# A change to a kernel

A Trainium2 kernel in raw Bass for eight cores. Each change is traced through the code before it is run; then its result is given, and at the end why.

## The reference

~~~python
import jax, jax.numpy as jnp
from jax import lax
import numpy as np
D_MODEL = 1024
BATCH = 2
SEQ = 8192
DEPTH = 2
N_META = 16
CONV_WIDTH = 3
N_HEADS = 16
HEAD_DIM = 64
N_KV_HEADS = 4
Q_PER_KV = N_HEADS // N_KV_HEADS
WINDOW = 128
BLOCK = 128
ROPE_THETA = 10000.0
N_GROUPS = 4
EXPERTS_PER_GROUP = 8
N_EXPERTS = N_GROUPS * EXPERTS_PER_GROUP
TOP_K = 2
D_EXPERT = 256
N_A_LAYERS = DEPTH // 2
N_B_LAYERS = DEPTH - N_A_LAYERS
NORM_EPS = 1e-5
NEG_INF = -1e30
kernel_name = "yoco_shortconv_swa_sink_hier_moe"
def rms_norm(x, g):
    xf = x.astype(jnp.float32)
    y = xf * lax.rsqrt(jnp.mean(xf * xf, axis=-1, keepdims=True) + NORM_EPS)
    return (y * g.astype(jnp.float32)).astype(x.dtype)
def rope(x, pos):
    half = HEAD_DIM // 2
    inv_freq = ROPE_THETA ** (-jnp.arange(half, dtype=jnp.float32) / half)
    ang = pos.astype(jnp.float32)[:, None] * inv_freq[None, :]
    cos = jnp.cos(ang)[None, :, None, :]
    sin = jnp.sin(ang)[None, :, None, :]
    xf = x.astype(jnp.float32)
    x1, x2 = xf[..., :half], xf[..., half:]
    out = jnp.concatenate([x1 * cos - x2 * sin, x2 * cos + x1 * sin], axis=-1)
    return out.astype(x.dtype)
def short_conv_mixer(xn, w_in, conv_w, w_out):
    gate_b, gate_c, v = jnp.split(xn @ w_in, 3, axis=-1)
    u = gate_c * v
    L = u.shape[1]
    up = jnp.pad(u, ((0, 0), (CONV_WIDTH - 1, 0), (0, 0)))
    conv = up[:, 0:L] * conv_w[0]
    for i in range(1, CONV_WIDTH):
        conv = conv + up[:, i:i + L] * conv_w[i]
    return (gate_b * conv) @ w_out
def _to_blocks(t, pad):
    widths = [(0, 0), (pad, 0)] + [(0, 0)] * (t.ndim - 2)
    t = jnp.pad(t, widths)
    return t.reshape((t.shape[0], t.shape[1] // BLOCK, BLOCK) + t.shape[2:])
def _band(tb):
    widths = [(0, 0), (1, 0)] + [(0, 0)] * (tb.ndim - 2)
    prev = jnp.pad(tb[:, :-1], widths)
    return jnp.concatenate([prev, tb], axis=2)
def shared_kv(h, kv_norm_g, w_kv, pos):
    B, L, _ = h.shape
    pad = (-L) % BLOCK
    k, v = jnp.split(rms_norm(h, kv_norm_g) @ w_kv, 2, axis=-1)
    k = rope(k.reshape(B, L, N_KV_HEADS, HEAD_DIM), pos)
    v = v.reshape(B, L, N_KV_HEADS, HEAD_DIM)
    return _band(_to_blocks(k, pad)), _band(_to_blocks(v, pad))
def sliding_window_attention(xn, w_q, w_o, sinks, k_band, v_band, pos):
    B, L, _ = xn.shape
    pad = (-L) % BLOCK
    n_blk = (L + pad) // BLOCK
    q = rope((xn @ w_q).reshape(B, L, N_HEADS, HEAD_DIM), pos)
    q = _to_blocks(q, pad).reshape(B, n_blk, BLOCK, N_KV_HEADS, Q_PER_KV, HEAD_DIM)
    s = jnp.einsum('bnqkgd,bnjkd->bnkgqj', q, k_band,
                   preferred_element_type=jnp.float32) * (HEAD_DIM ** -0.5)
    qi = jnp.arange(BLOCK)[:, None]
    kj = jnp.arange(2 * BLOCK)[None, :]
    diff = qi - kj + BLOCK
    band = (diff >= 0) & (diff < WINDOW)
    kpos = (jnp.arange(n_blk)[:, None] - 1) * BLOCK + kj - pad
    valid = band[None] & (kpos >= 0)[:, None, :]
    s = jnp.where(valid[None, :, None, None], s, NEG_INF)
    sink = jnp.broadcast_to(
        sinks.astype(jnp.float32).reshape(1, 1, N_KV_HEADS, Q_PER_KV, 1, 1),
        s.shape[:-1] + (1,))
    p = jax.nn.softmax(jnp.concatenate([s, sink], axis=-1), axis=-1)[..., :-1]
    o = jnp.einsum('bnkgqj,bnjkd->bnqkgd', p.astype(v_band.dtype), v_band)
    o = o.reshape(B, n_blk * BLOCK, N_HEADS * HEAD_DIM)[:, pad:]
    return o @ w_o
def hierarchical_moe(xn, rg_w, rg_b, re_w, re_b, w_gate, w_up, w_down):
    shape = xn.shape
    t = xn.reshape(-1, shape[-1])
    T = t.shape[0]
    g_logits = (t @ rg_w + rg_b).astype(jnp.float32)
    g_idx = jnp.argmax(g_logits, axis=-1)
    g_w = jnp.take_along_axis(jax.nn.softmax(g_logits, axis=-1), g_idx[:, None], axis=-1)
    e_logits = (t @ re_w + re_b).astype(jnp.float32).reshape(T, N_GROUPS, EXPERTS_PER_GROUP)
    e_sel = jnp.take_along_axis(e_logits, g_idx[:, None, None], axis=1)[:, 0]
    top_v, top_i = lax.top_k(e_sel, TOP_K)
    top_w = jax.nn.softmax(top_v, axis=-1) * g_w
    expert_id = g_idx[:, None] * EXPERTS_PER_GROUP + top_i
    combine = jnp.sum(jax.nn.one_hot(expert_id, N_EXPERTS, dtype=jnp.float32)
                      * top_w[..., None], axis=1).astype(t.dtype)
    out = jnp.zeros_like(t)
    for e in range(N_EXPERTS):
        hdn = jax.nn.silu(t @ w_gate[e]) * (t @ w_up[e])
        out = out + (hdn * combine[:, e:e + 1]) @ w_down[e]
    return out.reshape(shape)
def setup_inputs(seed: int = 0) -> dict:
    key = jax.random.key(seed)
    ks = jax.random.split(key, 21)
    D, F, E, G = D_MODEL, D_EXPERT, N_EXPERTS, N_GROUPS
    nrm = lambda k, s, sc: jax.random.normal(k, s, jnp.float32) * sc
    gain = lambda k, s: 1.0 + 0.02 * jax.random.normal(k, s, jnp.float32)
    return {
        "x": nrm(ks[0], (BATCH, SEQ, D), 1.0),
        "meta_tokens": nrm(ks[1], (N_META, D), 1.0),
        "conv_norm_g": gain(ks[2], (N_A_LAYERS, D)),
        "conv_w_in": nrm(ks[3], (N_A_LAYERS, D, 3 * D), D ** -0.5),
        "conv_w": nrm(ks[4], (N_A_LAYERS, CONV_WIDTH, D), CONV_WIDTH ** -0.5),
        "conv_w_out": nrm(ks[5], (N_A_LAYERS, D, D), D ** -0.5),
        "kv_norm_g": gain(ks[6], (D,)),
        "w_kv": nrm(ks[7], (D, 2 * N_KV_HEADS * HEAD_DIM), D ** -0.5),
        "attn_norm_g": gain(ks[8], (N_B_LAYERS, D)),
        "w_q": nrm(ks[9], (N_B_LAYERS, D, N_HEADS * HEAD_DIM), D ** -0.5),
        "w_o": nrm(ks[10], (N_B_LAYERS, N_HEADS * HEAD_DIM, D), (N_HEADS * HEAD_DIM) ** -0.5),
        "sinks": nrm(ks[11], (N_B_LAYERS, N_HEADS), 0.5),
        "ffn_norm_g": gain(ks[12], (DEPTH, D)),
        "router_group_w": nrm(ks[13], (DEPTH, D, G), D ** -0.5),
        "router_group_b": nrm(ks[14], (DEPTH, G), 0.01),
        "router_expert_w": nrm(ks[15], (DEPTH, D, E), D ** -0.5),
        "router_expert_b": nrm(ks[16], (DEPTH, E), 0.01),
        "w_gate": nrm(ks[17], (DEPTH, E, D, F), D ** -0.5),
        "w_up": nrm(ks[18], (DEPTH, E, D, F), D ** -0.5),
        "w_down": nrm(ks[19], (DEPTH, E, F, D), F ** -0.5),
        "final_norm_g": gain(ks[20], (D,)),
    }
def reference(x, meta_tokens, conv_norm_g, conv_w_in, conv_w, conv_w_out, kv_norm_g, w_kv,
              attn_norm_g, w_q, w_o, sinks, ffn_norm_g, router_group_w, router_group_b,
              router_expert_w, router_expert_b, w_gate, w_up, w_down, final_norm_g):
    B = x.shape[0]
    meta = jnp.broadcast_to(meta_tokens.astype(x.dtype)[None], (B, N_META, x.shape[-1]))
    h = jnp.concatenate([meta, x], axis=1)
    pos = jnp.arange(h.shape[1], dtype=jnp.int32)
    k_band, v_band = None, None
    for layer in range(DEPTH):
        if layer < N_A_LAYERS:
            i = layer
            h = h + short_conv_mixer(rms_norm(h, conv_norm_g[i]), conv_w_in[i], conv_w[i], conv_w_out[i])
        else:
            j = layer - N_A_LAYERS
            if j == 0:
                k_band, v_band = shared_kv(h, kv_norm_g, w_kv, pos)
            h = h + sliding_window_attention(rms_norm(h, attn_norm_g[j]), w_q[j], w_o[j], sinks[j],
                                             k_band, v_band, pos)
        h = h + hierarchical_moe(rms_norm(h, ffn_norm_g[layer]), router_group_w[layer],
                                 router_group_b[layer], router_expert_w[layer], router_expert_b[layer],
                                 w_gate[layer], w_up[layer], w_down[layer])
    h = rms_norm(h, final_norm_g)
    return h[:, N_META:]
~~~

## The kernel

This version passes the check below. Parts that the changes do not touch are left out, as marked.

~~~python
import numpy as np
from contextlib import ExitStack
import concourse.bass as bass
import concourse.mybir as mybir
from concourse.bass_utils import run_bass_kernel_spmd
F32 = mybir.dt.float32
BF16 = mybir.dt.bfloat16
ALU = mybir.AluOpType
AF = mybir.ActivationFunctionType
AX = mybir.AxisListType
I32 = mybir.dt.int32
U16 = mybir.dt.uint16
D = 1024
NCH = 8
# ... lines 15 to 18 left out
TT = HALO + OWN
NKV = TT - 2
NKB = NKV // 128
NE = 32
EPS = 1e-5
TW = 256
CAP = 160
OVROWS = 2048
NSLOT = 32 * CAP + 16 * OVROWS
def n_overflow(T):
    top = -(-(T - CAP) // 128)
    best = 0
    for k in range(1, 33):
        if k * (CAP + 1) > 2 * T:
            break
        best = max(best, min(k + (2 * T - k * (CAP + 1)) // 128, k * top))
    return best
CST = {}
NCST = 0
for _k, _n in (("base", 32), ("rest", 32), ("delta", 32), ("turn", 32), ("w4", 4), ("w32", 32), ("thr", 16), ("j", 40), ("i32", 32), ("one32", 32),
               ("p", 1)):
    CST[_k] = (NCST, _n)
    NCST += _n
NOV = [n_overflow(TT - 2), n_overflow(OWN)]
ALONE = 2
CONV_TILES = [(0, 130)] + [(HALO + TW * k, TW) for k in range(OWN // TW)]
TILES = [[(2, 128)] + [(HALO + TW * k, TW) for k in range(OWN // TW)], [(HALO + TW * k, TW) for k in range(OWN // TW)]]
NT0 = len(CONV_TILES)
class Eng:
    def __init__(self, eng, start):
        self.eng = eng
        self.start = start
        self.seen = {}
    def wait_ge(self, sem, n):
        n += self.start.get(sem.name, 0) if n > 0 else 0
        if n > self.seen.get(sem.name, 0):
# ... lines 55 to 61 stand in the diff
        return nc.dram_tensor(name, list(shape), dt, kind="ExternalInput").ap()
    xT_d = din("xT", [D, TT])
    gains_d = din("gains", [128, 6, 8])
    ident_d = din("ident", [128, 128])
    w_in_d = din("w_in", [8, 128, 3 * D])
    cw_d = din("cw", [128, 8, 3])
    w_out_d = din("w_out", [D, D])
    wk_d = din("wk", [128, 2048])
    wv_d = din("wv", [128, 2048])
    wq_d = din("wq", [128, 8192])
    wo_d = din("wo", [128, 8192])
    sinkrow_d = din("sinkrow", [2, 1024])
    esc_d = din("esc", [128, 2])
    mask_d = din("mask", [128, 256])
    cos_d = din("cos", [128, NKV])
    sin_d = din("sin", [128, NKV])
    kbias_d = din("kbias", [128, 3 * NKB])
    wr_d = din("wr", [2, D, 36])
    rb_d = din("rb", [2, 128, 36])
    wcat_d = [din("wcat%d" % l, [NE * 128, 6144]) for l in range(2)]
    cst_d = din("cst", [128, NCST])
    triu_d = din("triu", [128, 128])
    outT = nc.dram_tensor("outT", [D, OWN], F32, kind="ExternalOutput").ap()
    xs = nc.dram_tensor("xs", [NSLOT, D], U16).ap()
    ys = nc.dram_tensor("ys", [NSLOT, D], I32).ap()
    wb_d = [nc.dram_tensor("wb%d" % l, [NE * 128, 6144], BF16).ap() for l in range(2)]
    with ExitStack() as es:
        made, spare, start = {}, [], {}
        def S(name):
            if name not in made:
                fresh = name.rstrip("0123456789") in SOFT or not spare
                made[name] = es.enter_context(nc.semaphore(name)) if fresh else spare.pop()
            return made[name]
        def retire(names, n):
            for name in names:
                sem = made.pop(name)
# ... lines 98 to 112 left out
        def sb(stack, name, shape, dt):
            nsb[0] += 1
            return stack.enter_context(nc.sbuf_tensor("sb%d_%s" % (nsb[0], name), list(shape), dt))
# ... lines 116 to 120 left out
        ps = es.enter_context(nc.psum_tensor("psb", [128, 4096], F32))
# ... lines 122 to 131 left out
        arena = sb(es, "arena", [128, 4, 6144], BF16)
        flat = arena[:, :, :].rearrange("p a b -> p (a b)")
# ... lines 134 to 152 left out
        SEQS = []
        for l in range(2):
            seq, done = [], 0
            for e in range(NE):
                seq.append(("m", e))
                late, of = e - ALONE + 2, NE - ALONE
                want = (late * NOV[l] + of - 1) // of if late > 0 else 0
                while done < min(want, NOV[l]):
                    seq.append(("o", done))
                    done += 1
            SEQS.append(seq)
# ... lines 164 to 183 left out
        def gm(l, e):
            return e + NE * l
        def go(l, j):
            return j + NOV[0] * l
        nbar = [0]
        def barrier(waits, table=None):
# ... lines 190 to 195 left out
            if table is not None:
                overflow_dve(table)
# ... lines 198 to 202 left out
        def SS_pe(sq, bank, n, lo, hi):
            for c in range(lo, hi):
                mm = nc.tensor.matmul(ph(bank, 0, n), lhsT=onesb[:], rhs=sq[:, c, :n], start=(c == 0), stop=(c == NCH - 1))
            return mm
# ... lines 207 to 266 left out
        def dispatch_pe(l, d, i, B):
# ... lines 268 to 277 left out
            elif i == g["route"]:
# ... lines 279 to 281 left out
                for b in range(nb):
                    for c in range(NCH):
                        pe.wait_ge(S("x32"), 8 * D_ + c + 1)
                        mm = nc.tensor.matmul(ps[:, 3584 + 64 * b:3584 + 64 * b + 36], lhsT=B["x32"][:, c, 128 * b:128 * b + 128], rhs=B["wr"][:, c, :],
                                              start=(c == 0), stop=(c == NCH - 1))
                mm.then_inc(S("logits"), 1)
# ... lines 288 to 293 left out
            elif i == g["place"]:
# ... lines 295 to 301 left out
                for b in range(nb):
                    mm = nc.tensor.matmul(ps[:, base + 64:base + 96], lhsT=ones1[:], rhs=B["selb"][:, b, :], start=(b == 0), stop=(b == nb - 1))
                mm.then_inc(S("place"), 1)
        def rows_pe(l, d, b, B):
            pe.wait_ge(S("xnb"), 2 * tile_id(l, d) + 2)
            pv = ps[:, 3584:4096].bitcast(BF16)
            for c in range(NCH):
                mm = nc.tensor.transpose(out=pv[:, c * 128:(c + 1) * 128], in_=B["xnb"][:, c, 128 * b:128 * b + 128], identity=identb[:])
            mm.then_inc(S("rowsT"), 1)
# ... lines 311 to 413 left out
        def overflow_dve(l):
            J = NOV[l]
            room = arena[:, 3, :].bitcast(F32)
            le, lc = room[:, 800:800 + 32 * J], room[:, 800 + 32 * J:800 + 64 * J]
            O, at = {}, 512
            for k, n in (("nov", 32), ("cum", 32), ("ej", J), ("cp", J), ("bj", J), ("cn", J), ("ri", J), ("iv", J)):
                O[k] = room[:, at:at + n]
                at += n
            O["g"] = room[:, 0:512].rearrange("p (e x) -> p e x", e=32)
            le = le.rearrange("p (j x) -> p j x", j=J)
            lc = lc.rearrange("p (j x) -> p j x", j=J)
            jr = c_j[:, 0:J]
            def V(ins):
                nrv[0] += 1
                ins.then_inc(S("rv"), 1)
                dve.wait_ge(S("rv"), nrv[0])
            jx = lambda ap: ap.unsqueeze(2).to_broadcast([128, J, 32])
            xj = lambda ap: ap.unsqueeze(1).to_broadcast([128, J, 32])
            V(nc.vector.tensor_tensor(out=O["g"], in0=cnt[l][:].unsqueeze(2).to_broadcast([128, 32, 16]),
                                      in1=c_thr.unsqueeze(1).to_broadcast([128, 32, 16]), op=ALU.is_gt))
            V(nc.vector.tensor_reduce(out=O["nov"], in_=O["g"], axis=AX.X, op=ALU.add))
            V(nc.vector.tensor_tensor_scan(out=O["cum"], data0=c_one32, data1=O["nov"], initial=0.0, op0=ALU.mult, op1=ALU.add))
            V(nc.vector.tensor_tensor(out=le, in0=xj(O["cum"]), in1=jx(jr), op=ALU.is_le))
            V(nc.vector.tensor_reduce(out=O["ej"], in_=le, axis=AX.X, op=ALU.add))
            V(nc.vector.tensor_tensor(out=lc, in0=le, in1=xj(O["cum"]), op=ALU.mult))
            V(nc.vector.tensor_reduce(out=O["cp"], in_=lc, axis=AX.X, op=ALU.max))
            V(nc.vector.tensor_tensor(out=O["bj"], in0=jr, in1=O["cp"], op=ALU.subtract))
            V(nc.vector.tensor_tensor(out=le, in0=xj(c_i32), in1=jx(O["ej"]), op=ALU.is_equal))
            V(nc.vector.tensor_tensor(out=lc, in0=le, in1=xj(cnt[l][:]), op=ALU.mult))
            V(nc.vector.tensor_reduce(out=O["cn"], in_=lc, axis=AX.X, op=ALU.add))
            V(nc.vector.tensor_scalar(out=O["ri"], in0=O["bj"], scalar1=128.0, scalar2=c_p, op0=ALU.mult, op1=ALU.add))
            V(nc.vector.scalar_tensor_tensor(out=O["iv"], in0=O["cn"], scalar=-float(CAP), in1=O["ri"], op0=ALU.add, op1=ALU.is_le))
            V(nc.vector.tensor_scalar(out=O["iv"], in0=O["iv"], scalar1=float(1 << 20), scalar2=float(32 * CAP), op0=ALU.mult, op1=ALU.add))
            V(nc.vector.scalar_tensor_tensor(out=O["iv"], in0=O["ej"], scalar=float(OVROWS), in1=O["iv"], op0=ALU.mult, op1=ALU.add))
            V(nc.vector.tensor_tensor(out=O["iv"], in0=O["iv"], in1=O["ri"], op=ALU.add))
            V(nc.vector.tensor_scalar(out=O["ri"], in0=O["ri"], scalar1=-2.0, scalar2=float(-15 * OVROWS - 1), op0=ALU.mult, op1=ALU.add))
            V(nc.vector.scalar_tensor_tensor(out=O["ri"], in0=O["ej"], scalar=16.0, in1=O["ri"], op0=ALU.is_ge, op1=ALU.mult))
            V(nc.vector.tensor_tensor(out=O["iv"], in0=O["iv"], in1=O["ri"], op=ALU.add))
# ... lines 452 to 459 stand in the diff
            nc.gpsimd.dma_start(out=wb_d[l][e * 128:(e + 1) * 128, :], in_=wcat_d[l][e * 128:(e + 1) * 128, :]).then_inc(S("cp%d%d" % (l, i % 4)), 16)
        def load_w(l, e):
            g = gm(l, e)
            nc.gpsimd.dma_start(out=arena[:, g % 3, :], in_=wcat_d[l][e * 128:(e + 1) * 128, :]).then_inc(S("w%d" % (g % 3)), 16)
        def load_copied(l, e):
            g, i = gm(l, e), COPIED[l].index(e)
            sp.wait_ge(S("cp%d%d" % (l, i % 4)), 16 * (i // 4 + 1))
            nc.sync.dma_start(out=arena[:, g % 3, :], in_=wb_d[l][e * 128:(e + 1) * 128, :]).then_inc(S("wc%d" % (g % 3)), 16)
        def weights_at(l, e):
            g = gm(l, e)
            mine = [x for x in range(g + 1) if x % 3 == g % 3 and (x % NE in COPIED[x // NE]) == (e in COPIED[l])]
            return "wc%d" % (g % 3) if e in COPIED[l] else "w%d" % (g % 3), 16 * len(mine)
        nc.gpsimd.dma_start(out=h[:, :, x_cols(0)], in_=xT3[:, :, x_cols(0)]).then_inc(S("x0"), 16)
        nc.gpsimd.dma_start(out=triu[:], in_=triu_d[:]).then_inc(S("triu"), 16)
        nc.sync.dma_start(out=gains[:], in_=gains_d[:]).then_inc(S("consts"), 16)
        nc.sync.dma_start(out=ident[:], in_=ident_d[:]).then_inc(S("consts"), 16)
        nc.sync.dma_start(out=cst[:], in_=cst_d[:]).then_inc(S("consts"), 16)
        dve.wait_ge(S("consts"), 48)
        nc.vector.tensor_copy(out=identb[:], in_=ident[:])
        nc.vector.memset(ones1[:], 1.0)
        nc.vector.memset(onesb[:], 1.0 / D)
        nc.vector.memset(epsb[:], EPS)
        nc.vector.memset(cnt[0][:], 0.0)
        nc.vector.memset(cnt[1][:], 0.0).then_inc(S("made"), 1)
        pe.wait_ge(S("triu"), 16)
        for e in (pe, act, dve):
            e.wait_ge(S("made"), 1)
            e.wait_ge(S("consts"), 48)
        def phase_conv():
            with ExitStack() as st:
                w_out = sb(st, "w_out", [128, NCH, D], BF16)
                cw = sb(st, "cw", [128, 8, 3], F32)
                zrow = sb(st, "zrow", [128, D], BF16)
                rstd = sb(st, "rstdA", [128, TW], F32)
                xn = [sb(st, "xnA%d" % i, [128, NCH, TW], BF16) for i in range(2)]
                gcs = [sb(st, "gcs%d" % i, [128, TW], F32) for i in range(2)]
# ... lines 496 to 502 left out
                def wcol(j, c, part):
                    a = (j % 2) * 3072 + (c * 3 + part) * 128
                    return arena[:, j // 2, a:a + 128]
# ... lines 506 to 509 left out
                def conv_pool():
                    for j in range(8):
                        if j == 1:
                            nc.gpsimd.dma_start(out=h[:, :, x_cols(1)], in_=xT3[:, :, x_cols(1)]).then_inc(S("x1"), 16)
                        nc.gpsimd.dma_start(out=arena[:, j // 2, (j % 2) * 3072:(j % 2) * 3072 + 3072], in_=w_in_d[j]).then_inc(S("win%d" % j), 16)
# ... lines 515 to 522 left out
                    for k in range(STEPS):
                        for d in range(NT0):
                            dispatch_pool(0, d, k - 8 * (d + 1) - 7, B)
                        if k >= 12 and k % 4 == 0 and (k - 12) // 4 < len(COPIED[0]):
                            pool.wait_ge(S("jval"), min(k, NS))
                            copy_w(0, (k - 12) // 4)
                        if k == NS - 1:
                            for e in range(3):
                                pool.wait_ge(S("jval"), NS - 8 + 2 * e + 2)
                                load_w(0, e)
                def J_pe(s):
# ... lines 534 to 539 left out
                    for part, (bank, half) in enumerate(((bA, 0), (bA, 1), (bB, 0))):
                        if part == 2:
                            pe.wait_ge(S("u"), s - 1)
                        for c in range(NCH):
                            mm = nc.tensor.matmul(ph(bank, half, n), lhsT=wcol(j, c, part), rhs=xn[ti % 2][:, c, :n],
                                                  start=(c == 0), stop=(c == NCH - 1))
                        if part:
                            mm.then_inc(S(("jgate", "jval")[part - 1]), 1)
                def WOUT_pe(d, o):
# ... lines 549 to 552 left out
                    for jo in (2 * o, 2 * o + 1):
                        for c in range(NCH):
                            mm = nc.tensor.matmul(ph(4 + o % 2, jo % 2, n), lhsT=w_out[:, c, jo * 128:(jo + 1) * 128], rhs=y[d % 2][:, c, :n],
                                                  start=(c == 0), stop=(c == NCH - 1))
                    mm.then_inc(S("wo"), 1)
                def SSA_pe(ti, half):
# ... lines 559 to 561 left out
                    mm = SS_pe(xn[ti % 2], 6, CONV_TILES[ti][1], 4 * half, 4 * half + 4)
                    if half:
                        mm.then_inc(S("ssA"), 1)
# ... lines 565 to 698 left out
        def phase_moe(l):
            with ExitStack() as st:
                T2 = CAP - 128
                J = NOV[l]
                seq = SEQS[l]
                K = len(seq)
                G0 = len(SEQS[0]) * l
                wov = sb(st, "wov", [128, 6144], BF16)
                xo = [sb(st, "xo%d" % i, [128, D], BF16) for i in range(5)]
# ... lines 708 to 716 left out
                def w_of(kind, i):
                    if kind == "m":
                        return arena[:, gm(l, i) % 3, :]
                    return arena[:, 3, :] if go(l, i) % 2 == 0 else wov[:, :]
                def wait_weights(kind, i):
# ... lines 722 to 724 left out
                    else:
                        pe.wait_ge(S("wo%d" % (go(l, i) % 2)), 16 * (go(l, i) // 2 + 1))
# ... lines 727 to 729 left out
                        gh = e // 4 + 8 * l
                        sp.wait_ge(S("turn"), turn_id[("h", l, e // 4 - 2)] + 1 if e >= 8 else 0)
                        nc.sync.dma_start(out=xh[gh % 2][:].bitcast(U16), in_=xs[4096 + e * T2:4096 + e * T2 + 128, :]).then_inc(S("xh%d" % (gh % 2)), 16)
                    sp.wait_ge(S("turn"), turn_id[("m", l, e - 3)] + 1 if e >= 3 else 0)
                    nc.sync.dma_start(out=xg[g % 3][:].bitcast(U16), in_=xs[e * 128:(e + 1) * 128, :]).then_inc(S("xg%d" % (g % 3)), 16)
                def moe_sp():
                    for q in range(2):
                        sp.wait_ge(S("sc%d" % q), sc_count(q, NKB + 16 * l))
                    for e in range(3):
                        load_x(e)
                    for k in range(K):
                        for kk in (0, 1, 2, 3) if k == 0 else (k + 3,):
                            if kk < K and seq[kk][0] == "m" and seq[kk][1] + 3 < NE:
                                load_x(seq[kk][1] + 3)
                        kind, i = seq[k]
                        if kind == "m":
                            g = gm(l, i)
                            sp.wait_ge(S("ymc"), g + 1)
                            nc.sync.dma_start(out=ys[i * 128:(i + 1) * 128, :], in_=ym[g % 2][:].bitcast(I32)).then_inc(S("ym%d" % (g % 2)), 16)
                            if i + 3 < NE and i + 3 in COPIED[l]:
                                sp.wait_ge(S("down"), G0 + k + 1)
                                load_copied(l, i + 3)
                            sp.wait_ge(S("y67"), G0 + k + 1)
                            nc.sync.dma_start(out=ys[4096 + i * T2:4096 + (i + 1) * T2, :], in_=yh[g % 2][:].bitcast(I32)).then_inc(S("yh%d" % (g % 2)), 16)
                def load_xo(j):
                    g = go(l, j)
                    pool.wait_ge(S("turn"), turn_id[("o", l, j - 5)] + 1 if j >= 5 else 0)
                    gather(xo[g % 5][:].bitcast(U16), o_rx[l][:, j:j + 1], xs[:], NSLOT - 1).then_inc(S("xo%d" % (g % 5)), 16)
                def load_wo(j):
                    g = go(l, j)
                    pool.wait_ge(S("down"), unit_o[(l, j - 2)] + 1 if j >= 2 else 0)
                    if j == 0 and len(COPIED[l]) == NE:
                        for q in range(4):
                            pool.wait_ge(S("cp%d%d" % (l, q)), 16 * (NE // 4))
                    gather(w_of("o", j), o_rw[l][:, j:j + 1], (wb_d if len(COPIED[l]) == NE else wcat_d)[l][:], NE * 128 - 1).then_inc(S("wo%d" % (g % 2)), 16)
                def moe_pool():
# ... lines 766 to 779 stand in the diff
                                load_xo(seq[kk][1] + 5)
# ... lines 781 to 792 stand in the diff
                        pool.wait_ge(S("down"), max(unit_m[(0, 29)], unit_o[(0, NOV[0] - 1)]) + 1)
                        nc.gpsimd.dma_start(out=flat[:, 16384:18432], in_=wk_d[:]).then_inc(S("wk"), 16)
                        nc.gpsimd.dma_start(out=flat[:, 18432:20480], in_=wv_d[:]).then_inc(S("wv"), 16)
                def turn_pe(t, src):
                    n = turn_id[t]
                    if n >= 2:
                        name, v = turn_free[n - 2]
                        pe.wait_ge(S(name), v)
                    pv = ps[:, (n % 2) * 512:(n % 2) * 512 + 512].bitcast(BF16)
                    for c in range(NCH):
                        mm = nc.tensor.transpose(out=pv[:, c * 128:(c + 1) * 128], in_=src[:, c * 128:(c + 1) * 128], identity=identb[:])
                    mm.then_inc(S("turn"), 1)
                def XT_pe(k):
                    kind, i = seq[k]
                    if kind == "o":
                        g = go(l, i)
                        pe.wait_ge(S("xo%d" % (g % 5)), 16 * (g // 5 + 1))
                        turn_pe(("o", l, i), xo[g % 5])
                        return
                    if i % 4 == 0:
                        gh = i // 4 + 8 * l
                        pe.wait_ge(S("xh%d" % (gh % 2)), 16 * (gh // 2 + 1))
                        turn_pe(("h", l, i // 4), xh[gh % 2])
                    g = gm(l, i)
                    pe.wait_ge(S("xg%d" % (g % 3)), 16 * (g // 3 + 1))
                    turn_pe(("m", l, i), xg[g % 3])
                def x_of(kind, i):
                    return (xT[gm(l, i) % 5], CAP) if kind == "m" else (xU[go(l, i) % 3], 128)
                def GU_pe(k):
                    kind, i = seq[k]
                    G = G0 + k
                    x_, n = x_of(kind, i)
                    w_ = w_of(kind, i)
                    wait_weights(kind, i)
                    if kind == "m":
                        pe.wait_ge(*free_of(("h", l, i // 4)))
                    pe.wait_ge(*free_of((kind, l, i)))
                    pe.wait_ge(S("sil"), G)
                    for q in range(4):
# ... lines 832 to 834 left out
                        for c in range(NCH):
                            col = (q // 2) * 2048 + c * 256 + f * 128
                            mm = nc.tensor.matmul(ps[:, bank * 512 + f * n:bank * 512 + (f + 1) * n], lhsT=w_[:, col:col + 128], rhs=x_[:, c, 0:n],
                                                  start=(c == 0), stop=(c == NCH - 1))
                        if f:
                            mm.then_inc(S(("gate", "up")[q // 2]), 1)
# ... lines 841 to 843 left out
                def DN_pe(k):
                    kind, i = seq[k]
                    G = G0 + k
# ... lines 847 to 849 left out
                    for (a, b, bank) in parts:
# ... lines 851 to 854 left out
                        for f in range(2):
                            for half in range(2):
                                col = 4096 + f * 1024 + half * 512
                                mm = nc.tensor.matmul(ps[0:b - a, (bank + half) * 512:(bank + half + 1) * 512], lhsT=hd[G % 2][:, f, a:b],
                                                      rhs=w_[:, col:col + 512], start=(f == 0), stop=(f == 1))
                        mm.then_inc(S("down128" if bank == 4 else "down"), 1)
                def moe_pe():
# ... lines 862 to 865 left out
                    for k in range(K):
                        if k + 1 < K:
                            GU_pe(k + 1)
                        if k + 3 < K:
                            XT_pe(k + 3)
                        DN_pe(k)
                def XT_act(k):
                    kind, i = seq[k]
# ... lines 874 to 880 left out
                def GU_act(k):
                    kind, i = seq[k]
                    G = G0 + k
# ... lines 884 to 888 left out
                def DN_act(k):
                    kind, i = seq[k]
                    G = G0 + k
                    act.wait_ge(S("down"), G + 1)
# ... lines 893 to 896 left out
                    else:
                        g = go(l, i)
                        act.wait_ge(S("yo%d" % (g % 2)), 16 * (g // 2))
                        nc.scalar.activation(out=yo[g % 2][:], in_=ps[:, 3072:4096], func=AF.Copy).then_inc(S("y67"), 1)
                def moe_act():
                    XT_act(0)
                    XT_act(1)
                    GU_act(0)
                    XT_act(2)
                    for k in range(K):
                        if k + 1 < K:
                            GU_act(k + 1)
                        if k + 3 < K:
                            XT_act(k + 3)
                        DN_act(k)
                def XT_dve(k):
                    kind, i = seq[k]
                    if kind == "o":
                        n = turn_id[("o", l, i)]
                        dve.wait_ge(S("turn"), n + 1)
                        dve.wait_ge(S("up"), unit_o[(l, i - 3)] + 1 if i >= 3 else 0)
                        nc.vector.tensor_copy(out=xU[go(l, i) % 3][:], in_=ps[:, (n % 2) * 512:(n % 2) * 512 + 512].bitcast(BF16).rearrange("p (c x) -> p c x", c=NCH)
                                              ).then_inc(S("xt_dve"), 1)
                    elif i % 4 == 0:
                        n = turn_id[("h", l, i // 4)]
                        pv = ps[:, (n % 2) * 512:(n % 2) * 512 + 512].bitcast(BF16).rearrange("p (c x) -> p c x", c=NCH)
                        dve.wait_ge(S("turn"), n + 1)
                        for r in range(4):
                            dve.wait_ge(S("up"), unit_m[(l, i + r - 5)] + 1 if i + r >= 5 else 0)
                            nc.vector.tensor_copy(out=xT[gm(l, i + r) % 5][:, :, 128:CAP], in_=pv[:, :, 32 * r:32 * r + 32]).then_inc(S("xt_dve"), 1)
                def GU_dve(k):
                    kind, i = seq[k]
                    G = G0 + k
                    n = CAP if kind == "m" else 128
                    dve.wait_ge(S("up"), G + 1)
                    dve.wait_ge(S("sil"), G + 1)
                    dve.wait_ge(S("down"), G - 1)
                    nc.vector.tensor_tensor(out=hd[G % 2][:, :, 0:n], in0=ps[:, 1536:1536 + 2 * n].rearrange("p (f x) -> p f x", f=2),
                                            in1=sil[G % 2][:, :, 0:n], op=ALU.mult).then_inc(S("hd"), 1)
                def DN_dve(k):
                    kind, i = seq[k]
                    if kind == "m":
                        g = gm(l, i)
                        dve.wait_ge(S("down128"), g + 1)
# ... lines 941 to 946 stand in the diff
                    XT_dve(2)
                    for k in range(K):
                        if k + 1 < K:
                            GU_dve(k + 1)
                        if k + 3 < K:
                            XT_dve(k + 3)
                        DN_dve(k)
                moe_sp()
                moe_pool()
                moe_pe()
                moe_act()
                moe_dve()
                barrier(ys_landed(l))
        def ys_landed(l):
            nm, no = NE * (l + 1), NOV[0] + (NOV[1] if l else 0)
            return [("%s%d" % (w, p), 16 * ((n + 1 - p) // 2)) for w, n in (("ym", nm), ("yh", nm), ("yo", no)) for p in range(2)]
        def phase_stream():
            with ExitStack() as st:
                tiles = TILES[0]
                NT = len(tiles)
                R = 6
                wq3 = flat[:, 0:8192].rearrange("p (c d) -> p c d", c=NCH)
                wo3 = flat[:, 8192:16384].rearrange("p (c d) -> p c d", c=NCH)
                wk3 = flat[:, 16384:18432].rearrange("p (c d) -> p c d", c=NCH)
                wv3 = flat[:, 18432:20480].rearrange("p (c d) -> p c d", c=NCH)
                x32 = flat[:, 20480:24576].bitcast(F32).rearrange("p (c x) -> p c x", c=NCH)
                y1 = [sb(st, "y1_%d" % i, [128, D], F32) for i in range(2)]
                y2 = [sb(st, "y2_%d" % i, [128, D], F32) for i in range(2)]
                cs = [sb(st, "cs%d" % i, [128, 2, TW], BF16) for i in range(2)]
                kvalid = sb(st, "kvalid", [128, 3, NKB], F32)
                esc = sb(st, "esc", [128, 2], F32)
                mask = sb(st, "mask", [128, 256], BF16)
                tab = [sb(st, "tab%d" % i, [128, 1024], BF16) for i in range(2)]
                KA = sb(st, "KA", [128, R * 128], BF16)
                KB = sb(st, "KB", [128, R * 128], BF16)
                Vc = sb(st, "Vc", [128, 4, 4, 128], BF16)
# ... lines 983 to 989 left out
                OT = [sb(st, "OT%d" % i, [128, NCH, TW], BF16) for i in range(2)]
                PT = [sb(st, "PT%d" % i, [128, 1024], BF16) for i in range(3)]
# ... lines 992 to 1049 left out
                def XQ_pool(ti, hf):
                    n = tiles[ti][1]
                    pool.wait_ge(S("proj"), last_rope(ti - 1) + 1)
                    pool.wait_ge(S("xh"), 2 * ti + hf + 1)
                    for c in range(hf * 4, hf * 4 + 4):
                        nc.gpsimd.tensor_scalar(out=xq[:, c, :n], in0=x32[:, c, :n], scalar1=gains[:, 3, c:c + 1], scalar2=None,
                                                op0=ALU.mult).then_inc(S("xq"), 1)
                def stream_pool():
                    gather_y(0)
                    gather_y(1)
                    load_cs(0)
                    load_cs(1)
                    nc.gpsimd.dma_start(out=mask[:], in_=mask_d[:]).then_inc(S("tab"), 16)
                    for i in range(2):
                        nc.gpsimd.dma_start(out=flat[:, 4096 * i:4096 * i + 4096], in_=wq_d[:, 4096 * i:4096 * i + 4096]).then_inc(S("wq"), 16)
                    for i in range(2):
                        nc.gpsimd.dma_start(out=flat[:, 8192 + 4096 * i:12288 + 4096 * i], in_=wo_d[:, 4096 * i:4096 * i + 4096]).then_inc(S("woa"), 16)
                    for k in range(STEPS):
                        for ti in tiles_at(k, 10):
                            t0, n = tiles[ti]
                            r0 = ring((t0 - 2) // 128)
                            rope_pool(ti, k_rope(ti), KA[:, r0 * 128:r0 * 128 + n], KB[:, r0 * 128:r0 * 128 + n])
                            if ti == 0:
                                load_cs(2)
                        for ti, i in part_at(k, 12, 4):
                            n = tiles[ti][1]
                            rope_pool(ti, q_rope(ti, i), QA[ti % 2][:, i, :n], QB[ti % 2][:, i, :n])
                            if i == 3:
                                load_cs(ti + 2)
                        for ti in range(NT):
                            for b in blocks(ti):
                                if k == 8 * ti + 2 * (b - blk_of(0, ti)) + 3:
                                    gather_y(b + 2)
                        for ti, hf in part_at(k, 7, 2, 0):
                            XH_pool(ti, hf)
                        for ti, hf in part_at(k, 9, 2):
# ... lines 1086 to 1093 stand in the diff
                    nc.sync.dma_start(out=esc[:], in_=esc_d[:]).then_inc(S("tab2"), 16)
                    for i in range(2):
                        nc.sync.dma_start(out=es32[i], in_=sinkrow_d[i:i + 1, :]).then_inc(S("tab2"), 16)
                    nc.sync.dma_start(out=B["wr"][:], in_=wr_d[1].rearrange("(c p) f -> p c f", p=128)).then_inc(S("rw1"), 16)
                    nc.sync.dma_start(out=B["rb"][:], in_=rb_d[1]).then_inc(S("rw1"), 16)
                    sp.wait_ge(S("oproj"), 4 * (NT - 1))
                    sp.wait_ge(S("proj"), last_rope(NT - 1) + 1)
                    sp.wait_ge(S("vproj"), NT)
                    for e in range(3):
                        load_copied(1, e)
                def ones_blocks(kb):
                    return (kb < 5) + (kb < 7)
                def v_reads(b):
                    return 2 * b + 2 + sum(ones_blocks(x) for x in range(b))
                def v_done(b):
                    return v_reads(b) + ones_blocks(b)
                def wait_bank4(u):
                    name, v = bank4[u - 1] if u else ("rmul", 0)
                    pe.wait_ge(S(name), v)
                bank4 = []
                use4 = {}
                for k in range(STEPS):
                    for ti in tiles_at(k, 10):
                        use4[("k", ti)] = len(bank4)
                        bank4.append(("rmul", 4 * k_rope(ti) + 4))
                    for ti in tiles_at(k, 11):
                        use4[("v", ti)] = len(bank4)
                        bank4.append(("vcopy", v_reads(blocks(ti)[-1])))
                    for ti, i in part_at(k, 12, 4):
                        use4[("q", ti, i)] = len(bank4)
                        bank4.append(("rmul", 4 * q_rope(ti, i) + 4))
                def PROJ_pe(ti, w3, x_, col):
                    n = tiles[ti][1]
                    for half in range(2):
                        for c in range(NCH):
                            mm = nc.tensor.matmul(ph(4, half, n), lhsT=w3[:, c, col + half * 128:col + half * 128 + 128], rhs=x_[:, c, :n],
                                                  start=(c == 0), stop=(c == NCH - 1))
                    mm.then_inc(S("proj"), 1)
                def VPROJ_pe(ti):
# ... lines 1133 to 1135 left out
                    for b in blocks(ti):
                        bi = b - blk_of(0, ti)
                        for c in range(NCH):
                            mm = nc.tensor.matmul(ph(4, bi), lhsT=xk[:, c, 128 * bi:128 * bi + 128], rhs=wv3[:, c, :],
                                                  start=(c == 0), stop=(c == NCH - 1))
                    mm.then_inc(S("vproj"), 1)
                def SC_pe(ti, s):
# ... lines 1143 to 1149 left out
                    for n_, (K_, Q_) in enumerate(((KA, QA), (KB, QB))):
                        for m in range(2):
                            gs = slice(32 * (g0 + m), 32 * (g0 + m) + 32)
                            mm = nc.tensor.matmul(psum[m][:, :].rearrange("p (i x) -> p i x", i=4), lhsT=K_[gs, r * 128:r * 128 + 128],
                                                  rhs=Q_[q][gs, :, 128 * qb:128 * qb + 128], start=(n_ == 0), stop=(n_ == 1))
                    mm.then_inc(S("score"), 1)
                def PV_pe(ti, v):
                    V_ = unit(ti, v)
# ... lines 1158 to 1164 left out
                    for kbi, lhs in enumerate((Vp[:, (cur - 1) % 6, g, :], Vc[:, cur % 4, g, :])):
                        mm = nc.tensor.matmul(psum[bank][:, :], lhsT=lhs, rhs=PT[(2 * (V_ // 2) + kbi) % 3][:, (v % 2) * 512:(v % 2) * 512 + 512],
                                              start=(kbi == 0), stop=(kbi == 1))
                    mm.then_inc(S("pv"), 1)
                def OPROJ_pe(ti, o):
# ... lines 1170 to 1173 left out
                    for jo in (2 * o, 2 * o + 1):
                        for c in range(NCH):
                            mm = nc.tensor.matmul(ph(5, jo % 2, n), lhsT=wo3[:, c, jo * 128:(jo + 1) * 128], rhs=OT[ti % 2][:, c, :n],
                                                  start=(c == 0), stop=(c == NCH - 1))
                    mm.then_inc(S("oproj"), 1)
                def ZADD_pe(ti, b, hf):
# ... lines 1180 to 1182 left out
                    for c4 in range(4):
                        c = hf * 4 + c4
                        mm = nc.tensor.transpose(out=psum[6][:, c4 * 128:(c4 + 1) * 128], in_=y1[b % 2][:, c * 128:(c + 1) * 128], identity=ident[:])
                    mm.then_inc(S("zt"), 1)
# ... lines 1187 to 1229 left out
                def PV_act(ti, v):
                    V_ = unit(ti, v)
# ... lines 1232 to 1257 left out
                def stream_act():
# ... lines 1259 to 1263 left out
                    for k in range(STEPS):
# ... lines 1265 to 1274 left out
                        for ti in tiles_at(k, 7):
                            act.wait_ge(S("xh"), 2 * ti)
                            RS_act("K", ti, rstd, 6, tiles[ti][1])
# ... lines 1278 to 1284 left out
                        for ti in tiles_at(k, 5):
# ... lines 1286 to 1289 left out
                            SQ_act("K", xk, t0, n, 0, NCH)
# ... lines 1291 to 1372 left out
        def phase_final():
            with ExitStack() as st:
# ... lines 1375 to 1433 left out
                def final_pe():
                    for k in range(STEPS):
                        b = k - 2
                        if 0 <= b < NB:
                            pe.wait_ge(S("fmix"), b + 1)
                            pe.wait_ge(S("fadd"), 2 * (b - 3) + 2)
                            for c in range(NCH):
                                bank = 2 * (b % 3) + c // 4
                                mm = nc.tensor.transpose(out=ps[:, bank * 512 + (c % 4) * 128:bank * 512 + (c % 4) * 128 + 128],
                                                         in_=y1[b % AHEAD][:, c * 128:(c + 1) * 128], identity=ident[:])
                            mm.then_inc(S("fturn"), 1)
# ... lines 1445 to 1496 left out
def prep_shared(inp):
    f = lambda a: np.ascontiguousarray(a, dtype=np.float32)
    S = {}
# ... lines 1500 to 1527 left out
    for l in range(2):
        wg = inp["w_gate"][l].reshape(NE, 8, 128, 256).transpose(0, 2, 1, 3).reshape(NE * 128, 2048)
        wu = inp["w_up"][l].reshape(NE, 8, 128, 256).transpose(0, 2, 1, 3).reshape(NE * 128, 2048)
        wd = inp["w_down"][l].reshape(NE, 2, 128, D).transpose(0, 2, 1, 3).reshape(NE * 128, 2048)
# ... lines 1532 to 1540 left out
    down = e32 >= 16
    put("turn", np.where(down, -2.0, 0.0)[None])
    first = 32 * CAP + np.where(down, (e32 - 16) * OVROWS + OVROWS - 1 + CAP, e32 * OVROWS - CAP)
# ... lines 1544 to 1575 left out
def kernel(**inputs):
    inp = {k: np.asarray(v) for k, v in inputs.items()}
    S = prep_shared(inp)
# ... lines 1579 to 1586 left out
    res = run_bass_kernel_spmd(_NC_CACHE["nc"], in_maps, core_ids=list(range(8)))
# ... lines 1588 to 1592 left out
~~~

## The check

Each version is built for the chip and then run in the instruction-level simulator with its race detector on. The run must end, and the outputs must be finite and agree with the reference within bounds. A version can fail by a data race, a semaphore race, a deadlock, NaN or inf, wrong values, a read of memory that it has not written, or a refusal by the build. The simulator fills memory that was never written with NaN and refuses most reads of bytes that still belong to an earlier tile. The race detector takes semaphore waits and drains, with what follows from them, as order. Queue order serves between TensorE's matmuls and transposes, except in the row-tile case below; on another engine it does not order a compute instruction's write after an earlier compute instruction's read, whatever the distance. It also counts as data races, when nothing orders them, two engines on one PSUM bank and 32-partition quadrant, reads included; two matmuls from different row tiles of one tiling mode into one bank and quadrant; and two Pool instructions in which different Q7 cores both read or both write the same 16 partitions, the cores being counted from each operand's start partition. A wait on an engine's compute instruction covers its earlier compute instructions. Most reads of SBUF or PSUM bytes last written under another tensor's name are refused, padding included.

## Change 1, to the kernel above

~~~diff
--- before.py
+++ after.py
@@ -55,7 +55,7 @@
             self.seen[sem.name] = n
             self.eng.wait_ge(sem, n)
 SOFT = {"x", "win", "wout", "zero", "sc", "cp", "w", "xo", "wo", "yo", "wk", "wv", "ya", "yb", "cs", "tab", "wq", "woa", "fy"}
-COPIED = [list(range(3, NE, 2)), list(range(NE))]
+COPIED = [list(range(3, NE, 2)), [0, 1, 2] + list(range(3, NE, 2))]
 def build_program():
     nc = bass.Bass("TRN2", target_bir_lowering=False)
     def din(name, shape, dt=F32):
@@ -452,8 +452,8 @@
             V(nc.vector.tensor_copy(out=o_rx[l][:], in_=O["iv"]))
             V(nc.vector.tensor_scalar(out=O["ri"], in0=O["ej"], scalar1=128.0, scalar2=c_p, op0=ALU.mult, op1=ALU.add))
             nc.vector.tensor_copy(out=o_rw[l][:], in_=O["ri"]).then_inc(S("table"), 1)
-            dve.wait_ge(S("table"), 2 * l + 1)
-            nc.vector.memset(arena[:, 3, :], 0.0).then_inc(S("table"), 1)
+            dve.wait_ge(S("table"), 3 * l + 1)
+            nc.vector.memset(arena[:, 3, :].bitcast(F32), 0.0).then_inc(S("table"), 1)
         def copy_w(l, i):
             e = COPIED[l][i]
             pool.wait_ge(S("cp%d%d" % (l, i % 4)), 16 * (i // 4))
@@ -766,14 +766,16 @@
                     for q in range(2):
                         pool.wait_ge(S("sc%d" % q), sc_count(q, NKB + 16 * l))
                     for i in range(5):
-                        nc.gpsimd.memset(xo[i][:], 0.0)
-                    nc.gpsimd.memset(wov[:], 0.0).then_inc(S("cleared"), 1)
+                        mm = nc.gpsimd.memset(xo[i][:].bitcast(F32), 0.0)
+                    mm.then_inc(S("cleared"), 1)
                     pool.wait_ge(S("cleared"), l + 1)
-                    pool.wait_ge(S("table"), 2 * l + 2)
+                    pool.wait_ge(S("table"), 3 * l + 1)
                     for j in range(5):
                         load_xo(j)
                     for j in range(2):
+                        pool.wait_ge(S("table"), 3 * l + 2 + go(l, j) % 2)
                         load_wo(j)
+                    late = 0
                     for k in range(K):
                         for kk in (0, 1, 2, 3) if k == 0 else (k + 3,):
                             if kk < K and seq[kk][0] == "o" and seq[kk][1] + 5 < J:
@@ -781,12 +783,18 @@
                         kind, i = seq[k]
                         if kind == "m":
                             if i + 3 < NE and i + 3 not in COPIED[l]:
-                                pool.wait_ge(S("down"), G0 + k + 1)
-                                load_w(l, i + 3)
+                                if k + 1 < K and seq[k + 1][0] == "o" and seq[k + 1][1] + 2 < J:
+                                    late = i + 3
+                                else:
+                                    pool.wait_ge(S("down"), G0 + k + 1)
+                                    load_w(l, i + 3)
                         else:
                             g = go(l, i)
                             if i + 2 < J:
                                 load_wo(i + 2)
+                            if late:
+                                load_w(l, late)
+                                late = 0
                             pool.wait_ge(S("y67"), G0 + k + 1)
                             scatter(ys[:], o_rx[l][:, i:i + 1], yo[g % 2][:].bitcast(I32), NSLOT - 1).then_inc(S("yo%d" % (g % 2)), 16)
                     if l == 0:
@@ -941,6 +949,7 @@
                         dve.wait_ge(S("ym%d" % (g % 2)), 16 * (g // 2))
                         nc.vector.tensor_copy(out=ym[g % 2][:], in_=ps[:, 2048:3072]).then_inc(S("ymc"), 1)
                 def moe_dve():
+                    nc.vector.memset(wov[:].bitcast(F32), 0.0).then_inc(S("table"), 1)
                     XT_dve(0)
                     XT_dve(1)
                     GU_dve(0)
@@ -1086,8 +1095,8 @@
                             XQ_pool(ti, hf)
                         for d in range(NT - 1):
                             dispatch_pool(1, d, k - 8 * (d + 1) - 34, B)
-                        for i in range(NE):
-                            if k == 12 + 13 * i // 5:
+                        for i in range(len(COPIED[1])):
+                            if k == 12 + 13 * i // 3:
                                 copy_w(1, i)
                 def stream_sp():
                     nc.sync.dma_start(out=kvalid[:], in_=kbias_d.rearrange("p (v b) -> p v b", v=3)).then_inc(S("tab2"), 16)
~~~

### Trace

**Step 1. The hunks, in order.**
- `COPIED[1]` shrinks from all 32 experts to `[0, 1, 2]` plus odd 3..31, which is 3 + 15 = 18 entries. This touches `copy_w`, `load_copied`, `weights_at`, `load_wo`, and semaphores `cp1q`, `wcN` and `wN`.
- `overflow_dve`: the wait on `table` becomes `3 * l + 1`, and the clear of `arena[:, 3, :]` is written as F32.
- `moe_pool` head: `xo` memsets become F32, the `wov` memset leaves Pool, `cleared` moves to the last `xo` memset, and the `table` waits are renumbered, with one before each of the first two `load_wo`.
- `moe_pool` loop: `load_w` may be put off by one unit through `late`.
- `moe_dve`: a new first instruction clears `wov` and increments `table`.
- `stream_pool`: 18 copies, at `k == 12 + 13 * i // 3`.

**Step 2. Does the `table` count agree everywhere printed?** All increments come from DVE. In layer 0, the `o_rw` copy gives 1, the arena clear gives 2 and the `wov` clear gives 3. In layer 1 they give 4, 5 and 6. The DVE wait is 1 and then 4. Pool waits `3 * l + 1`, so 1 and then 4, before `load_xo`. The `o_rx` copy is earlier on DVE and carries its own `rv` wait, so the table value covers it. For `load_wo(j)` the target slot is arena slot 3 when `go` is even, else `wov`. The wait is `3 * l + 2 + go % 2`: layer 0, j=0 waits 2 (arena clear), j=1 waits 3 (`wov` clear). In layer 1 with odd `NOV[0]`, j=0 would go to `wov` and wait 6, then j=1 waits 5, already satisfied. With even `NOV[0]` they are 5 and 6. Each value matches the clear of the slot that is then gathered into. One engine, a strict FIFO, makes the increments, so no two increments compete for a value. Hidden users of `table`, if any, cannot be checked.

**Step 3. Can Pool's new wait deadlock?** The `wov` clear is the first statement of `moe_dve`, ahead of `XT_dve(0)`, and has no wait of its own. It needs only the barrier passed. Nothing Pool does later is needed for it, so the wait is met.

**Step 4. Who used `wov`'s bytes before DVE clears them?** Previously the Pool clear came after `pool.wait_ge(S("sc%d" % q), ...)`, the scatter wait. DVE has no such wait, and whether the barrier at the end of the preceding phase includes the scatters is left out. So the question is whether an unfinished scatter could still read the bytes under `wov`. `wov` is the first `sb` of its stack, 12288 bytes a partition. Tensors are freed on leaving their stack, so it falls on the start of the previous phase's stack. In `phase_conv` the first tensor is `w_out`, 8 x 1024 x 2 = 16384 bytes, which covers it whole; its readers are the matmuls of `WOUT_pe`. In `phase_stream` the first are `y1_0`, `y1_1` and `y2_0`, 4096 bytes each, 12288 together: exactly `wov`. They are gathered `ys` rows, consumed by engines (`ZADD_pe` reads `y1`), not dispatch sources. So no scatter source lies there, given that placement, and the engine barrier orders the consumers. The `xo` clears, which reach further buffers, stay behind the `sc` waits.

**Step 5. Operand rules of the clears.** `xo` is [128, 1024] BF16, so 512 F32 words; `wov` and arena slot 3 are 6144 BF16, 3072 words. All are SBUF, whole words, same tensor names, and zero has the same bits. `mm` is the fifth memset, and a wait on it covers the earlier four. The arena clear follows a DVE wait on the `o_rw` copy, which is the last read of `O["ri"]`; the `o_rx` copy was waited through `rv`. So the scratch reads are finished before it is overwritten.

**Step 6. Do the layer 1 weight loads count correctly?** `load_copied(1, e)` for e = 0..2 still finds its expert in `COPIED[1]`, at indices 0, 1, 2, so waits are 16 on `cp10`, `cp11`, `cp12`. The last, expert 31 at index 17, waits `cp11 >= 16 * 5`; indices 1, 5, 9, 13, 17 are five copies. Copies fall at k = 12, 16, 20, ..., 85; the old ones ran to 92, so all are within the loop.
For g = 32 (slot 2), `weights_at` counts copied x = 5, 11, 17, 23, 29, 32: `wc2 >= 96`, and SP made those six loads. For g = 36 (e = 4, slot 0), it counts 0, 6, 12, 18, 24, 30, 36: `w0 >= 112`; Pool made six loads in layer 0, and the seventh is `load_w(1, 4)`, put off through `late` from m1 to the o unit after it. The last Pool load is e = 30, put off through `late` from m27 to the o unit after it; e = 31 is SP's at m28. Every expert is loaded exactly once. This needs `w0..w2` to keep their values between layers; the calls to `retire` are not printed.

**Step 7. Is a slot overwritten early?** Expert i+3 shares a slot with expert i. SP waits `down >= G0 + k + 1`, and so does Pool in the undeferred branch. In the deferred branch the next unit is ("o", i') with i'+2 < J, and `load_wo(i' + 2)` first waits `unit_o[(l, i')] + 1`, which is G0 + k + 2. That exceeds the needed value, so `load_w(l, late)` without its own wait is ordered after expert i's down matmuls. The preceding DMA into that slot was waited by PE before it multiplied. `late` is set only when the next trip is certain to be an "o" trip, so it is always emptied before another is set.

**Step 8. Does the deferral make a cycle?** Let m i be unit k and the o unit k+1. Then m i+3 is unit k+4 at the earliest. PE issues `GU_pe(k+4)` in trip k+3, after `DN_pe(k+1)`, which is all the late load awaits. Before it, in trip k+1, Pool may run `load_xo`, waiting for the turn of unit k+4. PE does that after `GU_pe(k+2)`, whose weights are older. The late load precedes the `y67` wait of its trip. No circle forms.

**Step 9. The overflow weights of layer 1.** With 18 entries, `load_wo` selects `wcat_d[1]` and skips the `cp` waits. `wcat_d` is an external input, so every row is written. The gather casts F32 to BF16 on Pool's queue; the Trainium skill page "DMA: Bandwidth & Descriptors" ties casting DMAs to GpSimd, which this is. The copied path rounds the same values to BF16, so results stay alike. The even rows of `wb_d[1]` from 4 on are unwritten, and no printed reader touches them.

**Step 10. Weighing.** No printed line yields a fault. The riskiest new access is DVE's `wov` clear without the scatter wait; the layout (`w_out`, then `y1`/`y2` beneath it) and the barrier close it, while Pool's `table` wait orders the gather after it. What remains is unseen: the barrier's contents, and semaphore retirement affecting `w`. The forecast is a pass, with a race as the main alternative.

Verdict before the run: it passes the check (chance of passing: 84 in 100).

### Result

The version passed the check. It also gave the right result on a Trainium2 chip.

## Why change 1 passed

A near version produced NaN or inf:

~~~text
NonfiniteError: sb150_wov has 22 nan elements, 0.13427734375%
~~~

From that version to this one:

~~~diff
--- before.py
+++ after.py
@@ -453,4 +453,6 @@
             V(nc.vector.tensor_scalar(out=O["ri"], in0=O["ej"], scalar1=128.0, scalar2=c_p, op0=ALU.mult, op1=ALU.add))
             nc.vector.tensor_copy(out=o_rw[l][:], in_=O["ri"]).then_inc(S("table"), 1)
+            dve.wait_ge(S("table"), 3 * l + 1)
+            nc.vector.memset(arena[:, 3, :].bitcast(F32), 0.0).then_inc(S("table"), 1)
         def copy_w(l, i):
             e = COPIED[l][i]
@@ -765,11 +767,12 @@
                         pool.wait_ge(S("sc%d" % q), sc_count(q, NKB + 16 * l))
                     for i in range(5):
-                        mm = nc.gpsimd.memset(xo[i][:], 0.0)
+                        mm = nc.gpsimd.memset(xo[i][:].bitcast(F32), 0.0)
                     mm.then_inc(S("cleared"), 1)
                     pool.wait_ge(S("cleared"), l + 1)
-                    pool.wait_ge(S("table"), l + 1)
+                    pool.wait_ge(S("table"), 3 * l + 1)
                     for j in range(5):
                         load_xo(j)
                     for j in range(2):
+                        pool.wait_ge(S("table"), 3 * l + 2 + go(l, j) % 2)
                         load_wo(j)
                     late = 0
@@ -947,4 +950,5 @@
                         nc.vector.tensor_copy(out=ym[g % 2][:], in_=ps[:, 2048:3072]).then_inc(S("ymc"), 1)
                 def moe_dve():
+                    nc.vector.memset(wov[:].bitcast(F32), 0.0).then_inc(S("table"), 1)
                     XT_dve(0)
                     XT_dve(1)
~~~

The most fragile place is the clear of the overflow weight slots. An unused overflow block gets `O["ej"]` = 32, so `o_rw` is at least 32 × 128 = 4096, above the gather's bound `NE * 128 - 1` = 4095. Its rows are dropped and the slot keeps what it held. In the passing version `nc.vector.memset(wov[:].bitcast(F32), 0.0)` makes that zero, and `pool.wait_ge(S("table"), 3 * l + 2 + go(l, j) % 2)` puts the first gather after the clear. The arena clear does the same for the other slot and supplies the count in between.

The near version has no clear of `wov`, so `GU_pe` multiplies leftover bytes. The message fits: 22 is 0.13427734375 % of 16384 = 128 × 128, one `w_[:, col:col + 128]` operand. Only 22 NaNs, not 16384, point to leftover data rather than memory never written. Likely these are F32 bytes read as BF16, as left by `y1` and `y2` in layer 1; the message does not name the layer.

The rule, from code and message: a bounded gather leaves dropped rows untouched, and the check refuses NaN on the way. Such a block's `o_rx` also exceeds `NSLOT - 1` = 37887, so its scatter is dropped; on a chip the near version would likely lose nothing (not run).

The trace in hindsight. The forecast was right. Step 2 decided it: for each parity of `go` the `table` wait matches the clear of the slot gathered into, and step 3 shows that wait can be met. The trace never said why the clear is needed: `ej` = 32 gives indices from 4096, which the gather drops. Step 4 rested on a guess about stack placement and on the barrier's left-out lines; step 6 on the unprinted `retire` calls. The passing run settles those doubts for the simulator, and the chip's right result agrees for its run.

To carry over. When a change moves or removes the clear of a buffer filled by a bounds-checked gather, work out which indices are dropped, and check that each slot is cleared, and the clear waited for, before its first gather.
